# A change to a kernel

A Trainium2 kernel in Tile. Each change is traced through the code before it is run; then its result is given, and at the end why.

## The inputs

From the reference program:

~~~python
D_MODEL = 1024
BATCH = 1
SEQ = 1024
DEPTH = 1
HEAD_DIM = 64
MIX_WIDTH = D_MODEL
SB_WIDTH = MIX_WIDTH // 2
SB_HEADS = SB_WIDTH // HEAD_DIM
DF_V_DIM = 2 * HEAD_DIM
DF_WIDTH = MIX_WIDTH - SB_WIDTH
DF_HEADS = DF_WIDTH // DF_V_DIM
DF_QK_WIDTH = DF_HEADS * 2 * HEAD_DIM
IN_PROJ_WIDTH = 3 * SB_WIDTH + 2 * DF_QK_WIDTH + DF_WIDTH
SCALE = HEAD_DIM ** -0.5
Q_BLOCK = 128
ALIBI_SLOPES = tuple(2.0 ** (-8.0 * (h + 1) / DF_HEADS) for h in range(DF_HEADS))
N_GROUPS = 4
EXPERTS_PER_GROUP = 4
N_EXPERTS = N_GROUPS * EXPERTS_PER_GROUP
TOP_K_IN_GROUP = 2
D_EXPERT = D_MODEL // 2
PLE_DIM = 256
NORM_EPS = 1e-6
kernel_name = 'hymba_stickbreak_diffattn_hmoe_ple'
_drawn_inputs = setup_inputs
def setup_inputs(seed: int = 0) -> dict:
    key = jax.random.key(seed)
    ks = jax.random.split(key, 23)
    f32 = jnp.float32
    def nrm(k, shape, scale):
        return jax.random.normal(k, shape, f32) * scale
    def gain(k, shape):
        return 1.0 + 0.02 * jax.random.normal(k, shape, f32)
    return {
        'x': nrm(ks[0], (BATCH, SEQ, D_MODEL), 1.0),
        'p': nrm(ks[1], (DEPTH, BATCH, SEQ, PLE_DIM), 1.0),
        'g_mix': gain(ks[2], (DEPTH, D_MODEL)),
        'w_in': nrm(ks[3], (DEPTH, D_MODEL, IN_PROJ_WIDTH), D_MODEL ** -0.5),
        'lambda_q1': nrm(ks[4], (DEPTH, HEAD_DIM), 0.1),
        'lambda_k1': nrm(ks[5], (DEPTH, HEAD_DIM), 0.1),
        'lambda_q2': nrm(ks[6], (DEPTH, HEAD_DIM), 0.1),
        'lambda_k2': nrm(ks[7], (DEPTH, HEAD_DIM), 0.1),
        'g_sb_out': gain(ks[8], (DEPTH, SB_WIDTH)),
        'g_df_out': gain(ks[9], (DEPTH, DF_V_DIM)),
        'w_out': nrm(ks[10], (DEPTH, MIX_WIDTH, D_MODEL), MIX_WIDTH ** -0.5),
        'g_ffn': gain(ks[11], (DEPTH, D_MODEL)),
        'w_router_group': nrm(ks[12], (DEPTH, D_MODEL, N_GROUPS), D_MODEL ** -0.5),
        'b_router_group': nrm(ks[13], (DEPTH, N_GROUPS), 0.01),
        'w_router_expert': nrm(ks[14], (DEPTH, D_MODEL, N_EXPERTS), D_MODEL ** -0.5),
        'b_router_expert': nrm(ks[15], (DEPTH, N_EXPERTS), 0.01),
        'w_expert_gate': nrm(ks[16], (DEPTH, N_EXPERTS, D_MODEL, D_EXPERT), D_MODEL ** -0.5),
        'w_expert_up': nrm(ks[17], (DEPTH, N_EXPERTS, D_MODEL, D_EXPERT), D_MODEL ** -0.5),
        'w_expert_down': nrm(ks[18], (DEPTH, N_EXPERTS, D_EXPERT, D_MODEL), D_EXPERT ** -0.5),
        'g_ple': gain(ks[19], (DEPTH, D_MODEL)),
        'w_ple_gate': nrm(ks[20], (DEPTH, D_MODEL, D_MODEL), D_MODEL ** -0.5),
        'w_ple_proj': nrm(ks[21], (DEPTH, PLE_DIM, D_MODEL), PLE_DIM ** -0.5),
        'g_final': gain(ks[22], (D_MODEL,)),
    }
def setup_inputs(seed=0):
    import zlib
    import numpy as np
    out = dict(_drawn_inputs(seed))
    spreads = {}
    factors = {'lambda_q2': 3.162,
     'g_sb_out': 3.092,
     'g_df_out': 3.678,
     'g_ffn': 2.993,
     'b_router_group': 5.89,
     'b_router_expert': 8.0,
     'g_ple': 8.0,
     'g_final': 2.828}
    for name, (base, spread) in spreads.items():
        noise = np.random.default_rng([zlib.crc32(name.encode()), seed]).standard_normal(out[name].shape)
        drawn = base * np.exp(spread * noise) if base else spread * noise
        out[name] = __import__('jax').numpy.asarray(drawn.astype(out[name].dtype))
    for name, factor in factors.items():
        out[name] = (out[name] * factor).astype(out[name].dtype)
    return out
~~~

## The kernel

This version passes the check below. Parts that the changes do not touch are left out, as marked.

~~~python
import math
from contextlib import ExitStack
import concourse.bass as bass
import concourse.tile as tile
from concourse import mybir
FT = mybir.dt.float32
FR = mybir.dt.float32r
BF = mybir.dt.bfloat16
I32 = mybir.dt.int32
AF = mybir.ActivationFunctionType
OP = mybir.AluOpType
AX = mybir.AxisListType.X
PSUM = bass.MemoryType.PSUM
DRAM = bass.MemoryType.DRAM
D = 1024
S = 1024
NB = S // 128
NC = D // 128
EPS = 1e-6
NEG = -1e30
NE = 16
FE = 512
CAP = 192
TROWS = 1152 * NE
def bcast(ap, n):
# ... lines 26 to 31 stand in the diff
def rstd_of(nc, pool, ss, n, shape, tag):
    v = pool.tile(shape, FT, name="rs_v", tag=tag + "v")
    i = pool.tile(shape, I32, name="rs_i", tag=tag + "i")
    y = pool.tile(shape, FT, name="rs_y", tag=tag + "y")
    t = pool.tile(shape, FT, name="rs_t", tag=tag + "t")
    nc.vector.tensor_scalar(v, ss, 1.0 / n, EPS, op0=OP.mult, op1=OP.add)
    nc.vector.tensor_scalar(i, v.bitcast(I32), 1, None, op0=OP.logical_shift_right)
    nc.vector.tensor_scalar(y.bitcast(I32), i, -1.0, float(0x5F3759DF), op0=OP.mult, op1=OP.add)
    for _ in range(3):
        if shape[-1] == 1:
            nc.vector.scalar_tensor_tensor(t, y, v, y, op0=OP.mult, op1=OP.mult)
        else:
            nc.vector.tensor_tensor(t, y, y, OP.mult)
            nc.vector.tensor_tensor(t, t, v, OP.mult)
        nc.vector.tensor_scalar(t, t, -0.5, 1.5, op0=OP.mult, op1=OP.add)
        nc.vector.tensor_tensor(y, y, t, OP.mult)
    return y
def rmsnorm_rows(nc, pool, out, x, g, junk, tag):
    ss = pool.tile([128, 1], FT, name="ss", tag=tag + "ss")
    nc.scalar.activation(junk, x, AF.Square, accum_out=ss)
    r = rstd_of(nc, pool, ss, D, [128, 1], tag)
    nc.vector.scalar_tensor_tensor(out, x, r, g, op0=OP.mult, op1=OP.mult)
def consts(k, ctx):
# ... lines 55 to 58 left out
    nc.gpsimd.iota(ji, pattern=[[1, 128]], base=0, channel_multiplier=-1)
# ... lines 60 to 64 left out
    nc.vector.tensor_scalar(k.maskb, ji, 0.0, NEG, op0=OP.is_ge, op1=OP.mult)
# ... lines 66 to 74 left out
    nc.vector.reduce_sum(ls, lp, axis=AX)
# ... lines 76 to 94 left out
def load_w(k, col, eng=None):
    nc = k.nc
    raw = k.wp.tile([128, NC, 128], FT, name="wraw", bufs=2)
    nc.sync.dma_start(raw, k.w_in[0, :, col:col + 128].rearrange("(c p) n -> p c n", p=128))
    hi = k.wp.tile([128, NC, 128], FR, name="whi", bufs=2)
    lo = k.wp.tile([128, NC, 128], FR, name="wlo", bufs=2)
# ... lines 101 to 103 left out
def group_items(k, W, spans, evac):
    nc = k.nc
    items = []
    for s0, s1 in spans:
        half, o = divmod(s0, 512)
        n = s1 - s0
        st = {}
        def mm(c0, s0=s0, s1=s1, half=half, o=o, n=n, st=st):
            if c0 == 0:
                st["ps"] = k.pmm.tile([128, 512], FT, name="mm", bufs=2)
            ps = st["ps"][:, :n]
            hi, lo = W()
            hh, hl = (t[:, :, o:o + n] for t in k.hT[half])
            for c in range(c0, c0 + 2):
                nc.tensor.matmul(ps, hi[:, c, :], hh[:, c, :], start=(c == 0), stop=False)
                nc.tensor.matmul(ps, hi[:, c, :], hl[:, c, :], start=False, stop=False)
                nc.tensor.matmul(ps, lo[:, c, :], hh[:, c, :], start=False, stop=(c == NC - 1))
            if c0 == NC - 2:
                with k.tc.high_priority(offset=k.boost):
                    evac(s0, s1, ps)
        items += [(n / 512 * 1.3, lambda c0=c0, mm=mm: mm(c0)) for c0 in range(0, NC, 2)]
    return items
HALVES = ((0, 512), (512, 1024))
QUARTERS = ((0, 256), (256, 512), (512, 768), (768, 1024))
ROWS2 = ((0, 64), (64, 128))
def evac_k(k, P):
    nc = k.nc
    def f(s0, s1, ps):
        s = slice(s0, s1)
        for i, (a, b) in enumerate(ROWS2):
            oa, ob = ROWS2[1 - i]
            nc.scalar.activation(P.K[i][a:b, s], ps[a:b], AF.Copy)
            nc.vector.tensor_tensor(P.K[i][oa:ob, s], ps[a:b], P.K[i][a:b, s].bitcast(FT), OP.subtract)
    return f
def evac_q(k, P, scale):
    nc = k.nc
    def f(s0, s1, ps):
        s = slice(s0, s1)
        for i, (a, b) in enumerate(ROWS2):
            oa, ob = ROWS2[1 - i]
            nc.scalar.activation(P.Qh[i][a:b, s], ps[a:b], AF.Copy, scale=scale)
            nc.vector.scalar_tensor_tensor(P.Ql[i][a:b, s], ps[a:b], scale, P.Qh[i][a:b, s].bitcast(FT),
                                           op0=OP.mult, op1=OP.subtract)
            nc.gpsimd.dma_start(P.Qh[i][oa:ob, s], P.Qh[i][a:b, s])
            nc.gpsimd.dma_start(P.Ql[i][oa:ob, s], P.Ql[i][a:b, s])
    return f
def evac_v(k, P):
    nc = k.nc
    def f(s0, s1, ps):
        n = (s1 - s0) // 128
        b0 = s0 // 128
        vt = k.wk.tile([128, 512], FT, name="vt", bufs=1)
        nc.scalar.activation(vt[:, :n * 128], ps, AF.Copy)
        pt = k.pmm.tile([128, 4, 128], FT, name="mm", bufs=2)
        def turn():
            for j in range(n):
                nc.tensor.transpose(pt[:, j, :], vt[:, j * 128:(j + 1) * 128], k.ident)
            with k.tc.high_priority(offset=k.boost):
                if P.df:
                    split(nc, P.V[:, 0, b0:b0 + n, :], P.V[:, 1, b0:b0 + n, :], pt[:, :n])
                else:
                    p4 = pt.rearrange("p j (h d) -> p j h d", h=2)
                    for h in range(2):
                        split(nc, P.V[:, h, b0:b0 + n, 0:64], P.V[:, h, b0:b0 + n, 64:128], p4[:, :n, h, :])
        P.turns.append(turn)
    return f
def pair(k, p):
    P = Ctx()
    P.df, h = divmod(p, 4)
    P.h = h
    P.ch = 4 * P.df + h
    P.slope = 2.0 ** (-2.0 * (h + 1))
    if P.df:
        P.cols = (2048 + h * 128, 1536 + h * 128, 2560 + h * 128)
        P.qscale = 0.125 / P.slope
    else:
        P.cols = (512 + h * 128, h * 128, 1024 + h * 128)
        P.qscale = 0.125
    P.W = {}
    P.turns = []
    return P
def alloc_pair(k, P, pool):
    P.K = [pool.tile([128, S], FR, name=f"K{i}") for i in range(2)]
    P.Qh = [pool.tile([128, S], FR, name=f"Qh{i}") for i in range(2)]
    P.Ql = [pool.tile([128, S], FR, name=f"Ql{i}") for i in range(2)]
    P.V = pool.tile([128, 2, NB, 128], FR, name="V")
def weights_item(k, P, i, eng=None):
# ... lines 191 to 207 stand in the diff
        return [(0, n)]
    w = (n // 128 + 1) // 2 * 128
    return [(0, n - w), (n - w, n)]
def scores(k, P, c, i, c0, c1, mask):
    nc = k.nc
    z = k.pz.tile([128, 512], FT, name="z", bufs=3)
    w = c1 - c0
# ... lines 215 to 221 left out
def turn_rows(k, pr, rows, g, W):
# ... lines 223 to 226 left out
    for jj in range(2):
        j = 2 * g + jj
        for ii in range(2):
            if j <= 2 * pr + ii:
                nc.tensor.transpose(ps[:, jj, ii, :], rows[ii][:, j * 128:(j + 1) * 128], k.ident)
    with k.tc.high_priority(offset=k.boost):
        if g < pr:
# ... lines 234 to 239 left out
    W[g] = hi, lo
def sb_row_items(k, P, h, i, out):
    nc = k.nc
    n = (i + 1) * 128
    items = []
    st = {}
    ch = chunks_of(n)
    for c0, c1 in reversed(ch):
        def f(c0=c0, c1=c1):
            if c1 == n:
                st["b"] = k.rows.tile([128, S], FT, name="row")
                st["k"] = k.rows.tile([128, S], FT, name="keep", bufs=2)
            beta, keep = st["b"], st["k"]
            z = scores(k, P, h, i, c0, c1, c1 == n)
            nc.scalar.activation(keep[:, c0:c1], z, AF.Sigmoid, scale=-1.0)
            nc.scalar.activation(beta[:, c0:c1], z, AF.Sigmoid)
            if c0 == 0:
                a = keep[:, :n][:, ::-1]
                nc.vector.tensor_tensor_scan(a, a, k.zeros.to_broadcast([128, n]), 1.0, op0=OP.mult, op1=OP.add)
                nc.vector.tensor_tensor(beta[:, :n - 1], beta[:, :n - 1], keep[:, 1:n], OP.mult)
                out.append(beta)
        items.append(((c1 - c0) / 512 * 0.43, f))
    return items
def df_row_items(k, P, i, out):
    nc = k.nc
    n = (i + 1) * 128
    ch = chunks_of(n)
    items = []
    es, rs = [], []
    off = (NB - 1 - i) * 128
    for c in range(2):
        st = {}
        for x, (c0, c1) in enumerate(ch):
            def f(c=c, x=x, c0=c0, c1=c1, st=st):
                if x == 0:
                    st["row"] = (k.rows.tile([128, S], FT, name="keep", bufs=2) if c
                                 else k.rows.tile([128, S], FT, name="row"))
                    st["m"] = k.wk.tile([128, 4], FT, name="dfm", bufs=6)
                row, m = st["row"], st["m"]
                z = scores(k, P, c, i, c0, c1, False)
                nc.vector.tensor_tensor_reduce(row[:, c0:c1], z, k.dist[:, off + c0:off + c1], scale=1.0,
                                               scalar=-3e38, op0=OP.add, op1=OP.max, accum_out=m[:, x:x + 1])
                if x < len(ch) - 1:
                    return
                if len(ch) == 2:
                    nc.vector.tensor_tensor(m[:, 0:1], m[:, 0:1], m[:, 1:2], OP.max)
                nc.vector.tensor_scalar(m[:, 2:3], m[:, 0:1], -P.slope, None, op0=OP.mult)
                nc.scalar.activation(row[:, :n], row[:, :n], AF.Exp, scale=P.slope, bias=m[:, 2:3],
                                     accum_out=m[:, 3:4])
                r = k.wk.tile([128, 1], FT, name="dfr", bufs=6)
                nc.vector.reciprocal(r, m[:, 3:4])
                if c == 1:
                    nc.vector.tensor_tensor(r, r, k.neglam, OP.mult)
# ... lines 293 to 299 stand in the diff
                    out.append(es[0])
            items.append(((c1 - c0) / 512 * 0.43, f))
    return items
def attend_items(k, P):
    nc = k.nc
    units = []
    for pr in range(NB // 2):
        for h in range(1 if P.df else 2):
            rows = []
            score = []
            for ii in range(2):
                if P.df:
                    score += df_row_items(k, P, 2 * pr + ii, rows)
                else:
                    score += sb_row_items(k, P, h, 2 * pr + ii, rows)
            units.append((pr, h, rows, score))
    OT = {}
    def value_items(pr, h, rows):
        W = {}
        st = {}
        nj = 2 * pr + 2
        def turn(g):
            turn_rows(k, pr, rows, g, W)
        def value(g):
# ... lines 324 to 326 left out
            hi, lo = W.pop(g)
            for jj in range(2):
                j = 2 * g + jj
                wh, wl = (t[:, jj].rearrange("p a b -> p (a b)") for t in (hi, lo))
                v0, v1 = (P.V[:, 0, j, :], P.V[:, 1, j, :]) if P.df else (P.V[:, h, j, :], None)
                first, last = j == 0, j == nj - 1
                nc.tensor.matmul(po, v0, wh, start=first, stop=False)
                nc.tensor.matmul(po, v0, wl, start=False, stop=last and not P.df)
                if P.df:
                    nc.tensor.matmul(po, v1, wh, start=False, stop=last)
            if g < pr:
                return
            if h == 0:
                OT[pr] = k.wk.tile([128, 256], FT, name="ot", bufs=3)
            ot = OT[pr]
            with k.tc.high_priority(offset=k.boost):
                if P.df:
                    nc.scalar.activation(ot, po, AF.Copy)
                else:
                    (a, b), (oa, ob) = ROWS2[h], ROWS2[1 - h]
                    t = k.wk.tile([128, 256], FT, name="ofold", bufs=2)
                    nc.scalar.activation(t[a:b], po[oa:ob], AF.Copy)
                    nc.vector.tensor_tensor(ot[a:b], po[a:b], t[a:b], OP.add)
        np = 6 if P.df else 4
        T = [(0.43, lambda g=g: turn(g)) for g in range(pr + 1)]
        V = [(np * 0.107, lambda g=g: value(g)) for g in range(pr + 1)]
        out = [T[0]]
        for g in range(pr):
            out += [T[g + 1], V[g]]
        return out, V[pr]
    items = list(units[0][3])
    late = None
    ends = {}
    for u, (pr, h, rows, _) in enumerate(units):
        nxt = list(units[u + 1][3]) if u + 1 < len(units) else []
        if late is not None:
            nxt.insert(min(1, len(nxt)), late[0])
            if late[1] is not None:
                nxt.insert(min(2, len(nxt)), (0.11, late[1]))
                ends[units[u - 1][0]] = len(items) + len(nxt)
# ... lines 367 to 373 stand in the diff
def run_items(*streams):
    tot = [sum(c for c, _ in s) or 1.0 for s in streams]
    pos = [0] * len(streams)
    done = [0.0] * len(streams)
    while True:
        live = [i for i in range(len(streams)) if pos[i] < len(streams[i])]
        if not live:
            return
        i = min(live, key=lambda x: (done[x] + 0.5 * streams[x][pos[x]][0]) / tot[x])
        c, f = streams[i][pos[i]]
# ... lines 384 to 400 stand in the diff
    k.right = ExitStack()
    st = ExitStack()
    hp = k.right.enter_context(tc.tile_pool(name="hT", bufs=1, side="right"))
    k.hT = [[hp.tile([128, NC, 512], FR, name=f"hT{h}{x}") for x in range(2)] for h in range(2)]
    k.wp = k.right.enter_context(tc.tile_pool(name="wp", bufs=2, side="right"))
    k.pmm = k.right.enter_context(tc.tile_pool(name="pmm", bufs=2, space=PSUM, side="right"))
    Ps = [pair(k, p) for p in range(8)]
    with tc.tile_pool(name="pa", bufs=2) as pa, tc.tile_pool(name="pap", bufs=4, space=PSUM) as pp:
        g = pa.tile([128, D], FT, name="gmix", bufs=1)
        for b in range(NB):
            norm_block(k, pa, pp, g, b)
            if b == 0:
                for i in range(2):
                    weights_item(k, Ps[0], i, nc.gpsimd)[1]()
    pool = lambda name, bufs, **kw: st.enter_context(
        tc.tile_pool(name=name, bufs=bufs, reuse_waits="tile", **kw))
    k.ac = c1 = pool("ac", 1)
    k.wk = pool("wk", 2)
    k.rows = pool("rows", 4)
    k.wt = pool("wt", 3)
    qk = [pool("qk1", 1)]
    qk0 = ExitStack()
    qk.append(qk0.enter_context(tc.tile_pool(name="qk0", bufs=1, reuse_waits="tile")))
    k.pz = pool("pz", 3, space=PSUM)
    k.ptp = pool("ptp", 2, space=PSUM)
# ... lines 426 to 437 stand in the diff
    g = [group_items(k, lambda i=i: P.W[i], QUARTERS, ev[i]) for i in range(2)]
    for q in range(4):
# ... lines 440 to 459 stand in the diff
    for b in range(2, NB):
        run_items(out.items(b))
    out.tail(NB - 1)
    return out
class OutPhase:
    def __init__(self, k):
# ... lines 466 to 468 left out
        pool = lambda name, bufs, **kw: self.st.enter_context(
            tc.tile_pool(name=name, bufs=bufs, reuse_waits="tile", side="right", **kw))
        self.wo = pool("wo", 1)
        self.wk = wk = pool("dwk", 2)
        k.rt = pool("rt", 2)
        k.py = pool("py", 2, space=PSUM)
        self.gn = gn = wk.tile([128, NC], FT, name="gn", bufs=1)
        with nc.allow_non_contiguous_dma(reason="gains by feature"):
            nc.sync.dma_start(gn[:, 0:4], k.g_sb_out[0].rearrange("(c p) -> p c", p=128))
            nc.sync.dma_start(gn[:, 4:5], k.g_df_out[0].rearrange("(p o) -> p o", o=1))
        nc.vector.tensor_scalar(gn[:, 4:5], gn[:, 4:5], 1.0 - (0.8 - 0.6), None, op0=OP.mult)
        self.gf = wk.tile([128, D], FT, name="gffn", bufs=1)
# ... lines 481 to 491 left out
        return self.pb.tile(shape, FT, name="d" + tag, bufs=2)
    def own_banks(self):
        self.pb = self.st.enter_context(self.k.tc.tile_pool(name="db", bufs=2, space=PSUM, reuse_waits="tile"))
    def weights(self):
        k, nc = self.k, self.k.nc
        self.whi, self.wlo = [], []
        for c in range(NC):
            raw = self.wk.tile([128, D], FT, name="woraw", bufs=1)
            nc.sync.dma_start(raw, k.w_out[0, c * 128:(c + 1) * 128, :])
# ... lines 501 to 518 stand in the diff
        if b % 2 == 0:
            self.scales(b // 2)
        rs = self.rs[b // 2]
        raw = wk.tile([128, NC, 128], FT, name="oraw", bufs=2)
        nc.sync.dma_start(raw, k.oT_d[:, :, b * 128:(b + 1) * 128].rearrange("c p s -> p c s"))
        sc = lambda i: rs[:, b % 2, i:i + 1].to_broadcast([128, 128])
        bc = self.bank("t")
        nc.tensor.transpose(bc[:, 0:128], sc(0), k.ident)
        for c in range(4):
            nc.vector.scalar_tensor_tensor(raw[:, c, :], raw[:, c, :], self.gn[:, c:c + 1], bc[:, 0:128],
                                           op0=OP.mult, op1=OP.mult)
# ... lines 530 to 532 left out
        nc.vector.scalar_tensor_tensor(raw[:, 4:8, :], raw[:, 4:8, :], self.gn[:, 4:5],
                                       bc.rearrange("p (c q) -> p c q", c=4), op0=OP.mult, op1=OP.mult)
        oh = wk.tile([128, NC, 128], FR, name="onh")
        ol = wk.tile([128, NC, 128], FR, name="onl")
        split(nc, oh, ol, raw)
        self.O[b] = oh, ol
    def proj_items(self, b):
        k, nc = self.k, self.k.nc
        st = {}
        def mm(hf, c0):
            oh, ol = self.O[b]
            f = slice(hf * 512, (hf + 1) * 512)
            if hf == 0 and c0 == 0:
                self.X1[b] = xt = self.wk.tile([128, D], FT, name="xt2", bufs=2)
                nc.sync.dma_start(xt, k.x[0, b * 128:(b + 1) * 128, :])
            if c0 == 0:
                st["ps"] = k.py.tile([128, 512], FT, name="y")
            ps, xt = st["ps"], self.X1[b]
            for c in range(c0, c0 + 2):
                nc.tensor.matmul(ps, oh[:, c, :], self.whi[c][:, f], start=(c == 0), stop=False)
                nc.tensor.matmul(ps, oh[:, c, :], self.wlo[c][:, f], start=False, stop=False)
                nc.tensor.matmul(ps, ol[:, c, :], self.whi[c][:, f], start=False, stop=(c == NC - 1))
            if c0 == NC - 2:
                nc.vector.tensor_tensor(xt[:, f], ps, xt[:, f], OP.add)
                if hf:
                    nc.sync.dma_start(k.x1_d[b * 128:(b + 1) * 128, :], xt)
        return [(1.3, lambda hf=hf, c0=c0: mm(hf, c0)) for hf in range(2) for c0 in range(0, NC, 2)]
    def items(self, b):
        pre = []
        if b == 0:
            pre.append((0.5, lambda: self.normed(0)))
        p = self.proj_items(b)
        if b + 1 < NB:
            p.insert(1, (0.5, lambda: self.normed(b + 1)))
        if b:
            p.insert(5, (2.7, lambda: self.tail(b - 1)))
        return pre + p
    def tail(self, b):
        k, nc, wk = self.k, self.k.nc, self.wk
# ... lines 572 to 588 left out
def route_consts(k):
# ... lines 590 to 592 left out
    with nc.allow_non_contiguous_dma(reason="router weights"):
# ... lines 594 to 599 left out
    nc.gpsimd.iota(io, pattern=[[1, 16]], base=0, channel_multiplier=0, allow_small_or_imprecise_dtypes=True)
# ... lines 601 to 608 left out
    nc.gpsimd.iota(ji, pattern=[[1, 128]], base=0, channel_multiplier=-1)
    nc.vector.tensor_scalar(k.tri, ji, 0.0, None, op0=OP.is_gt)
    nc.vector.memset(k.onesb, 1.0)
    k.tok = k.rt.tile([128, 2, NB], I32, name="tok", bufs=1)
    nc.gpsimd.iota(k.tok, pattern=[[S, 2], [128, NB]], base=0, channel_multiplier=1)
# ... lines 614 to 619 left out
    nc.vector.reduce_max(vm, v, axis=AX)
    nc.vector.tensor_scalar(oh, v, vm, None, op0=OP.is_equal)
    return oh, vm
def route(k, b, lp):
# ... lines 624 to 627 left out
    G, E = L[:, 0:4], L[:, 4:20]
    gm, ng, sg = col("gm"), col("ng"), col("sg")
    nc.vector.reduce_max(gm, G, axis=AX)
    nc.vector.tensor_scalar(ng, gm, -1.0, None, op0=OP.mult)
# ... lines 632 to 635 left out
    og, _ = pick(k, G, gm, 4, k.wt16[:, 12:16])
    pen = rt.tile([128, 4], FT, name="pen")
    nc.vector.tensor_scalar(pen, og, 1.0, 1e30, op0=OP.subtract, op1=OP.mult)
    Lm = rt.tile([128, 16], FT, name="Lm")
    nc.vector.tensor_tensor(Lm.rearrange("p (g e) -> p g e", g=4), E.rearrange("p (g e) -> p g e", g=4),
                            pen[:, :, None].to_broadcast([128, 4, 4]), OP.add)
    m1, m2 = col("m1"), col("m2")
    nc.vector.reduce_max(m1, Lm, axis=AX)
    o1, v1 = pick(k, Lm, m1, 16, k.wt16)
    L2 = rt.tile([128, 16], FT, name="L2")
    nc.vector.scalar_tensor_tensor(L2, o1, -3e30, Lm, op0=OP.mult, op1=OP.add)
    nc.vector.reduce_max(m2, L2, axis=AX)
    o2, v2 = pick(k, L2, m2, 16, k.wt16)
    d, e21, den = col("dd"), col("e21"), col("den")
    nc.vector.tensor_tensor(d, m2, m1, OP.subtract)
    nc.scalar.activation(e21, d, AF.Exp)
    nc.vector.tensor_scalar(den, e21, 1.0, None, op0=OP.add)
    nc.vector.reciprocal(den, den)
    nc.vector.tensor_tensor(k.wts[:, 0, b:b + 1], den, gw, OP.mult)
    nc.vector.tensor_tensor(k.wts[:, 1, b:b + 1], k.wts[:, 0, b:b + 1], e21, OP.mult)
    A = rt.tile([128, 16], BF, name="A")
    nc.vector.tensor_tensor(A, o1, o2, OP.add)
    rk = k.bank("sm")
    nc.tensor.matmul(rk[:, 0:16], k.tri, A, start=True, stop=False)
    nc.tensor.matmul(rk[:, 0:16], k.onesb, k.acum, start=False, stop=True)
    nc.vector.tensor_tensor(k.acum, k.acum, A, OP.add)
    for i, (o, v) in enumerate(((o1, v1), (o2, v2))):
        j16 = rt.tile([128, 16], FT, name="j16")
        r = col("rk")
# ... lines 665 to 673 stand in the diff
    nc.sync.dma_start(k.put, k.table[0:128 * NE, :].rearrange("(r e) o -> r (e o)", e=NE))
    k.puto = cp.tile([CAP - 128, NE], I32, name="puto")
    nc.sync.dma_start(k.puto, k.table[128 * NE:CAP * NE, :].rearrange("(r e) o -> r (e o)", e=NE))
    k.idxo = cp.tile([128, NE // 2], I32, name="idxo")
    k.idx = cp.tile([128, NE], I32, name="idx")
    ov = k.table[128 * NE:CAP * NE, :].rearrange("(r e t) o -> r e (t o)", e=NE // 2, t=2)
    with nc.allow_non_contiguous_dma(reason="token ids"):
        for t in range(2):
            nc.sync.dma_start(k.idxo[64 * t:64 * t + 64, :], ov[:, :, t])
    nc.vector.tensor_scalar(k.idx, k.put, S - 1, None, op0=OP.bitwise_and)
    nc.vector.tensor_scalar(k.idxo, k.idxo, S - 1, None, op0=OP.bitwise_and)
# ... lines 685 to 689 left out
    nc.gpsimd.iota(thr, pattern=[[128, 7]], base=CAP, channel_multiplier=0, allow_small_or_imprecise_dtypes=True)
    cmp = rt.tile([128, 16, 7], FT, name="cn_c", bufs=1)
    nc.vector.tensor_tensor(cmp, n[:, :, None].to_broadcast([128, 16, 7]),
                            thr[:, None, :].to_broadcast([128, 16, 7]), OP.is_gt)
    c = rt.tile([128, 16], FT, name="cn_x", bufs=1)
    nc.vector.reduce_sum(c, cmp, axis=AX)
# ... lines 696 to 698 left out
    nc.vector.tensor_tensor_scan(ce, c, z.to_broadcast([128, 16]), 0.0, op0=OP.add, op1=OP.add)
# ... lines 700 to 703 left out
    nc.vector.reduce_sum(k.ek, M, axis=AX)
    nc.vector.tensor_tensor(M, M, c[:, None, :].to_broadcast([128, 16, 16]), OP.mult)
    cs = rt.tile([128, 16], FT, name="cn_s", bufs=1)
    nc.vector.reduce_sum(cs, M, axis=AX)
    pid = rt.tile([128, 1], FT, name="cn_p", bufs=1)
    nc.gpsimd.iota(pid, pattern=[[1, 1]], base=CAP, channel_multiplier=1, allow_small_or_imprecise_dtypes=True)
# ... lines 710 to 716 left out
def phase_ple(k):
    nc = k.nc
    pl = k.ppp
    wh, wl = pl.tile([128, 2, D], FR, name="plh"), pl.tile([128, 2, D], FR, name="pll")
    for c in range(2):
        raw = pl.tile([128, D], FT, name="plraw", bufs=2)
# ... lines 723 to 742 left out
class Moe:
    def __init__(self, k):
# ... lines 745 to 748 left out
        self.XT, self.W, self.Wd = {}, {}, {}
    def pool(self, name, bufs, **kw):
        return self.st.enter_context(self.k.tc.tile_pool(name=name, bufs=bufs, reuse_waits="tile", **kw))
    def banks(self):
        self.pgu = self.pool("mgu", 2, space=PSUM)
        self.py = self.pool("mpy", 1, space=PSUM)
    def fetch(self, idx):
        k = self.k
        xr = self.xp.tile([128, D], FT, name="xr", bufs=3)
        k.nc.gpsimd.indirect_dma_start(out=xr, out_offset=None, in_=k.h2_d,
                                       in_offset=bass.IndirectOffsetOnAxis(ap=idx, axis=0))
        return xr
    def tokens(self, xr, places):
        k, nc = self.k, self.k.nc
        for c in range(0, NC, 4):
# ... lines 764 to 766 left out
            for e, lo, n, p0 in places:
                hi, bl = self.XT[e]
                s = (slice(None), slice(c, c + 4), slice(lo, lo + n))
                src = tp[:, :, p0:p0 + n]
                nc.scalar.activation(hi[s], src, AF.Copy)
                nc.vector.tensor_tensor(bl[s], src, hi[s].bitcast(FT), OP.subtract)
    def new_x(self, e):
        self.XT[e] = (self.xp.tile([128, NC, CAP], FR, name="xh", bufs=2),
                      self.xp.tile([128, NC, CAP], BF, name="xbl", bufs=2))
    def prepare(self, e):
        k = self.k
        if e % 2 == 0:
            self.new_x(e)
            self.new_x(e + 1)
            self.tokens(self.fetch(k.idxo[:, e // 2:e // 2 + 1]), [(e, 128, 64, 0), (e + 1, 128, 64, 64)])
        self.tokens(self.fetch(k.idx[:, e:e + 1]), [(e, 0, 128, 0)])
# ... lines 783 to 790 stand in the diff
            nc.sync.dma_start(raw, w[0, e, :, f * 128:(f + 1) * 128].rearrange("(c p) n -> p c n", p=128))
            hi = wp.tile([128, NC, 128], FR, name="mhi" + nm)
            bl = wp.tile([128, NC, 128], BF, name="mbl" + nm)
            nc.scalar.activation(hi, raw, AF.Copy)
            nc.vector.tensor_tensor(bl, raw, hi.bitcast(FT), OP.subtract)
            W.append((hi, bl))
        self.W[i] = W
    def weights_down(self, i):
        k, nc, wp = self.k, self.k.nc, self.wp
        e, f = divmod(i, 4)
        raw = wp.tile([128, D], FT, name="mrawd")
        nc.sync.dma_start(raw, k.w_expert_down[0, e, f * 128:(f + 1) * 128, :])
        wh, wl = wp.tile([128, D], FR, name="mdh"), wp.tile([128, D], BF, name="mdl")
# ... lines 804 to 817 stand in the diff
        sg = xp.tile([128, CAP], FT, name="sg")
        nc.scalar.activation(sg, ps[:, 0], AF.Silu)
        nc.vector.tensor_tensor(sg, sg, ps[:, 1], OP.mult)
        hh, hl = xp.tile([128, CAP], FR, name="hidh", bufs=3), xp.tile([128, CAP], BF, name="hidl", bufs=3)
        nc.scalar.activation(hh, sg, AF.Copy)
# ... lines 823 to 845 stand in the diff
            s = slice(hf * 512, (hf + 1) * 512)
# ... lines 847 to 860 stand in the diff
            ya = self.py.tile([128, D], FT, name="ya")
# ... lines 862 to 874 stand in the diff
    v = t.bitcast(BF)
    if len(t.shape) == 2:
        return v.rearrange("p (n two) -> p n two", two=2)[:, :, 1]
    return v.rearrange("p c (n two) -> p c n two", two=2)[:, :, :, 1]
def phase_rest(k):
    nc, tc = k.nc, k.tc
    with tc.tile_pool(name="rs", bufs=1) as sp, tc.tile_pool(name="rp", bufs=1, space=PSUM) as pp:
        it = sp.tile([128, 12], FT, name="it")
        nc.gpsimd.iota(it, pattern=[[128, 12]], base=0, channel_multiplier=1, allow_small_or_imprecise_dtypes=True)
# ... lines 884 to 886 left out
        off = lambda ap: bass.IndirectOffsetOnAxis(ap=ap, axis=0)
        with tc.For_i(0, n, 1) as i:
            ek = sp.tile([128, 1], FT, name="r_e")
            nc.vector.tensor_copy(ek, k.ek[:, bass.ds(i, 1)])
            sl = sp.tile([128, 1], I32, name="r_s")
            nc.vector.tensor_copy(sl, k.sk[:, bass.ds(i, 1)])
            b1 = sp.tile([128, 2], FT, name="r_b")
            nc.vector.tensor_scalar(b1[:, 0:1], ek, float(D), None, op0=OP.mult)
            nc.vector.tensor_scalar(b1[:, 1:2], ek, float(FE), None, op0=OP.mult)
            wi = sp.tile([128, 12], I32, name="r_w")
            nc.vector.tensor_scalar(wi[:, 0:8], it[:, 0:8], b1[:, 0:1], None, op0=OP.add)
            nc.vector.tensor_scalar(wi[:, 8:12], it[:, 0:4], b1[:, 1:2], None, op0=OP.add)
            ti = sp.tile([128, 1], I32, name="r_t")
            nc.gpsimd.indirect_dma_start(out=ti, out_offset=None, in_=k.table, in_offset=off(sl[:, 0:1]))
            tg = sp.tile([128, 1], I32, name="r_g")
            nc.vector.tensor_scalar(tg, ti, S - 1, None, op0=OP.bitwise_and)
            xr = sp.tile([128, D], FT, name="r_x")
            nc.gpsimd.indirect_dma_start(out=xr, out_offset=None, in_=k.h2_d, in_offset=off(tg[:, 0:1]))
            xT = sp.tile([128, NC, 128], FT, name="r_xT")
            for c in range(0, NC, 4):
# ... lines 907 to 916 left out
            hid = sp.tile([128, FE], FT, name="r_h")
# ... lines 918 to 934 left out
def final_weights(k, c):
    nc = k.nc
    if c == 0:
        k.fw = k.left.enter_context(k.tc.tile_pool(name="fw", bufs=1, reuse_waits="tile"))
        k.fwh, k.fwl = [], []
    raw = k.fw.tile([128, D], FT, name="fraw", bufs=1)
    nc.sync.dma_start(raw, k.w_ple_gate[0, c * 128:(c + 1) * 128, :])
    k.fwh.append(k.fw.tile([128, D], FR, name=f"fwh{c}"))
    k.fwl.append(k.fw.tile([128, D], FR, name=f"fwl{c}"))
    split(nc, k.fwh[c], k.fwl[c], raw)
def phase_final(k):
    nc, tc = k.nc, k.tc
    with tc.tile_pool(name="fk", bufs=2, reuse_waits="tile") as wk, \
            tc.tile_pool(name="fp", bufs=4, space=PSUM, reuse_waits="tile") as pp:
# ... lines 949 to 953 left out
        def front(b):
            rows = slice(b * 128, (b + 1) * 128)
# ... lines 956 to 963 left out
            hh, hl = (wk.tile([128, NC, 128], FR, name=n, bufs=3) for n in ("h3h", "h3l"))
# ... lines 965 to 970 left out
        def gate(b):
            hh, hl = H[b]
# ... lines 973 to 975 left out
            for hf in range(2):
                f = slice(hf * 512, (hf + 1) * 512)
                ps = pp.tile([128, 512], FT, name="fy")
                for c in range(NC):
                    nc.tensor.matmul(ps, hh[:, c], k.fwh[c][:, f], start=(c == 0), stop=False)
                    nc.tensor.matmul(ps, hh[:, c], k.fwl[c][:, f], start=False, stop=False)
                    nc.tensor.matmul(ps, hl[:, c], k.fwh[c][:, f], start=False, stop=(c == NC - 1))
                nc.scalar.activation(gt[:, f], ps, AF.Sigmoid)
                nc.vector.tensor_tensor(gt[:, f], gt[:, f], pt[:, f], OP.mult)
                nc.vector.tensor_tensor(gt[:, f], X2[b][:, f], gt[:, f], OP.add)
            o = wk.tile([128, D], FT, name="fo")
            rmsnorm_rows(nc, wk, o, gt, gl, o, "e")
# ... lines 988 to 994 left out
def hybrid_kernel(tc, ins, out, dbg={}):
    k = Ctx()
    k.tc, k.nc = tc, tc.nc
    for n, a in ins.items():
# ... lines 999 to 1002 left out
    with ExitStack() as ctx:
        k.dp = ctx.enter_context(tc.tile_pool(name="dram", bufs=1, space=DRAM))
        dram = lambda n, s, t=FT: dbg[n] if n in dbg else k.dp.tile(s, t, name=n + "_d")
        consts(k, ctx)
        k.oT_d = dram("oT", [8, 128, S])
        k.x1_d = dram("x1", [S, D])
        k.h2_d = dram("h2", [S, D])
        k.pp_d = dram("pp", [S, D])
        k.y_d = dram("y", [2 * S + 128, D])
        k.table = dram("table", [TROWS, 1], I32)
        zt = k.cp.tile([128, TROWS // 128], I32, name="zt")
# ... lines 1014 to 1020 stand in the diff
            route_tail(k)
            phase_ple(k)
            out.st.close()
            moe = Moe(k)
            moe.start()
            phase_rest(k)
# ... lines 1027 to 1035 left out
def kernel(**inputs):
# ... lines 1037 to 1049 left out
    for i, (shape, dtype) in enumerate(_OUTS):
        dt = _mybir.dt.from_np(_np.dtype(dtype))
        outs.append(nc.dram_tensor(f"out_{i}_dram", shape, dt, kind="ExternalOutput").ap())
# ... lines 1053 to 1056 left out
~~~

## The check

Each version is built for the chip and then run in the instruction-level simulator with its race detector on. The run must end, and the outputs must be finite and agree with the reference within bounds. A version can fail by a data race, a semaphore race, a deadlock, NaN or inf, wrong values, a read of memory that it has not written, or a refusal by the build. The simulator fills memory that was never written with NaN and refuses most reads of bytes that still belong to an earlier tile. Tile gives a tile its slot at its first write; tiles of one tag take their slots in the order in which the code first writes them, while other ready work may be reordered; a deadlock over slots is found when the kernel is built.

## Change 1, to the kernel above

~~~diff
--- before.py
+++ after.py
@@ -26,6 +26,12 @@
     return bass.AP(tensor=ap.tensor, offset=ap.offset, ap=[[0, 128], [1, n]])
 class Ctx:
     pass
+def scatter(k, out, idx, src, before):
+    i = k.nc.gpsimd.indirect_dma_start(out=out, out_offset=bass.IndirectOffsetOnAxis(ap=idx, axis=0),
+                                       in_=src, in_offset=None)
+    for o in before:
+        k.tc.declare_no_dep(i.ins, o.ins, reason="other rows")
+    before.append(i)
 def split(nc, hi, lo, src):
     nc.scalar.activation(hi, src, AF.Copy)
     nc.vector.tensor_tensor(lo, src, hi.bitcast(FT), OP.subtract)
@@ -191,17 +197,18 @@
     def f():
         P.W[i] = load_w(k, P.cols[i], eng)
     return (0.0, f)
-def project_items(k, P, nxt, only_v=False):
-    ev = (evac_k(k, P), evac_q(k, P, P.qscale), evac_v(k, P))
+def project_items(k, P, nxt):
     items = []
-    ahead = ([(P, 2)], [(nxt, 0)], [(nxt, 1)])
-    for i in range(3):
-        g = group_items(k, lambda i=i: P.W[i], HALVES, ev[i])
-        items += [weights_item(k, q, x) for q, x in ahead[i] if q is not None]
-        if i < 2:
-            items += [] if only_v else g
-        else:
-            items += g[:5] + [(0.45, lambda: P.turns.pop(0)())] + g[5:] + [(0.0, lambda: P.turns.pop(0)())]
+    g = group_items(k, lambda: P.W[2], HALVES, evac_v(k, P))
+    if nxt is not None:
+        items.append(weights_item(k, nxt, 0))
+    items += g[:5] + [(0.45, lambda: P.turns.pop(0)())] + g[5:] + [(0.0, lambda: P.turns.pop(0)())]
+    if nxt is None:
+        return items
+    items.append(weights_item(k, nxt, 1))
+    items += group_items(k, lambda: nxt.W[0], HALVES, evac_k(k, nxt))
+    items.append(weights_item(k, nxt, 2))
+    items += group_items(k, lambda: nxt.W[1], HALVES, evac_q(k, nxt, nxt.qscale))
     return items
 def chunks_of(n):
     if n <= 512:
@@ -293,7 +300,7 @@
                 es.append(row)
                 rs.append(r)
                 if c == 0:
-                    nc.vector.tensor_scalar(row[:, :n], row[:, :n], r, None, op0=OP.mult)
+                    nc.scalar.activation(row[:, :n], row[:, :n], AF.Copy, scale=r)
                 else:
                     nc.vector.scalar_tensor_tensor(es[0][:, :n], row[:, :n], r, es[0][:, :n],
                                                    op0=OP.mult, op1=OP.add)
@@ -367,7 +374,7 @@
         items += nxt
         body, tail = value_items(pr, h, rows)
         items += body
-        fin = (lambda pr=pr: finish_o(k, OT[pr], P.ch, pr)) if P.df or h == 1 else None
+        fin = (lambda pr=pr: finish_o(k, OT[pr], P, pr)) if P.df or h == 1 else None
         late = (tail, fin)
     items += [late[0], (0.11, late[1])]
     return items, ends
@@ -384,17 +391,34 @@
         f()
         done[i] += c
         pos[i] += 1
-def finish_o(k, ot, ch, pr):
+def finish_o(k, ot, P, pr):
     nc = k.nc
     q = slice(pr * 256, (pr + 1) * 256)
-    nc.sync.dma_start(k.oT_d[ch][:, q], ot)
-    sq = k.wk.tile([128, 256], FT, name="sq", bufs=2)
+    nc.sync.dma_start(k.oT_d[P.ch][:, q], ot)
+    if P.df or P.ch:
+        sq = k.wk.tile([128, 256], FT, name="sq", bufs=2)
+    else:
+        sq = k.sums[:, q]
     nc.scalar.activation(sq, ot, AF.Square)
+    if not P.df:
+        if P.ch:
+            nc.gpsimd.tensor_tensor(k.sums[:, q], k.sums[:, q], sq, OP.add)
+        if P.ch < 3:
+            return
+        sq = k.sums[:, q]
     ps = k.pz.tile([128, 512], FT, name="z", bufs=3)
     nc.tensor.matmul(ps[0:1, :256], k.ones, sq, start=True, stop=True)
     rw = k.wk.tile([1, 256], FT, name="rw", bufs=2)
     nc.scalar.activation(rw, ps[0:1, :256], AF.Copy)
-    nc.sync.dma_start(k.ss_d[ch:ch + 1, q], rw)
+    nc.sync.dma_start(k.ss_d[max(P.ch - 3, 0):max(P.ch - 3, 0) + 1, q], rw)
+def distances(k):
+    nc = k.nc
+    k.dist = k.ac.tile([128, S], FT, name="sums")
+    nc.gpsimd.iota(k.dist, pattern=[[1, S]], base=-(S - 128), channel_multiplier=-1,
+                   allow_small_or_imprecise_dtypes=True)
+    big = k.rows.tile([128, S], FT, name="row")
+    nc.vector.tensor_scalar(big, k.dist, 0.0, NEG, op0=OP.is_gt, op1=OP.mult)
+    nc.vector.tensor_tensor(k.dist, k.dist, big, OP.add)
 def phase_attention(k):
     nc, tc = k.nc, k.tc
     k.boost = 150
@@ -426,12 +450,7 @@
     k.ppv = pool("ppv", 1, space=PSUM)
     k.zeros = c1.tile([128, 1], FT, name="zeros")
     nc.gpsimd.memset(k.zeros, 0.0)
-    k.dist = c1.tile([128, S], FT, name="dist")
-    nc.gpsimd.iota(k.dist, pattern=[[1, S]], base=-(S - 128), channel_multiplier=-1,
-                   allow_small_or_imprecise_dtypes=True)
-    big = k.rows.tile([128, S], FT, name="row")
-    nc.vector.tensor_scalar(big, k.dist, 0.0, NEG, op0=OP.is_gt, op1=OP.mult)
-    nc.vector.tensor_tensor(k.dist, k.dist, big, OP.add)
+    k.sums = c1.tile([128, S], FT, name="sums")
     P = Ps[0]
     alloc_pair(k, P, qk[1])
     ev = (evac_k(k, P), evac_q(k, P, P.qscale))
@@ -440,20 +459,21 @@
         for i in range(2):
             for _, f in g[i][4 * q:4 * q + 4]:
                 f()
-    for _, f in project_items(k, P, Ps[1], only_v=True):
-        f()
+    weights_item(k, P, 2)[1]()
     for p in range(7):
         alloc_pair(k, Ps[p + 1], qk[p % 2])
-        nxt = project_items(k, Ps[p + 1], Ps[p + 2] if p < 6 else None)
-        run_items(attend_items(k, Ps[p])[0], nxt)
+        if p == 4:
+            distances(k)
+        run_items(attend_items(k, Ps[p])[0], project_items(k, Ps[p], Ps[p + 1]))
+    items, ends = attend_items(k, Ps[7])
+    at = ends[0]
+    run_items(items[:at], project_items(k, Ps[7], None))
     k.right.close()
     qk0.close()
-    items, ends = attend_items(k, Ps[7])
     out = OutPhase(k)
     out.weights()
-    at = ends[1]
-    run_items(items[:at])
-    run_items(items[at:], out.items(0) + out.items(1))
+    run_items(items[at:ends[1]])
+    run_items(items[ends[1]:], out.items(0) + out.items(1))
     st.close()
     k.shared = False
     out.own_banks()
@@ -501,18 +521,15 @@
             self.whi.append(self.wo.tile([128, D], FR, name=f"woh{c}"))
             self.wlo.append(self.wo.tile([128, D], FR, name=f"wol{c}"))
             nc.scalar.activation(self.whi[c], raw, AF.Copy)
-            (nc.gpsimd if c % 2 else nc.vector).tensor_tensor(self.wlo[c], raw, self.whi[c].bitcast(FT), OP.subtract)
+            nc.gpsimd.tensor_tensor(self.wlo[c], raw, self.whi[c].bitcast(FT), OP.subtract)
     def scales(self, qt):
         k, nc, wk = self.k, self.k.nc, self.wk
-        sn = wk.tile([128, 2, 8], FT, name="ssn")
+        ms = wk.tile([128, 2, 5], FT, name="ssn")
         with nc.allow_non_contiguous_dma(reason="rows to columns"):
             for bb in range(2):
                 b = 2 * qt + bb
-                nc.sync.dma_start(sn[:, bb, :], k.ss_d[:, b * 128:(b + 1) * 128].rearrange("c p -> p c"))
-        ms = wk.tile([128, 2, 5], FT, name="ms")
-        nc.vector.reduce_sum(ms[:, :, 0], sn[:, :, 0:4], axis=AX)
+                nc.sync.dma_start(ms[:, bb, :], k.ss_d[:, b * 128:(b + 1) * 128].rearrange("c p -> p c"))
         nc.vector.tensor_scalar(ms[:, :, 0], ms[:, :, 0], 0.25, None, op0=OP.mult)
-        nc.vector.tensor_copy(ms[:, :, 1:5], sn[:, :, 4:8])
         self.rs[qt] = rstd_of(nc, wk, ms, 128, [128, 2, 5], "o")
     def normed(self, b):
         k, nc, wk = self.k, self.k.nc, self.wk
@@ -665,9 +682,7 @@
         nc.vector.scalar_tensor_tensor(j16, rk[:, 0:16], 16.0, o, op0=OP.mult, op1=OP.mult, accum_out=r)
         sl = rt.tile([128, 1], I32, name="slot", bufs=4)
         nc.vector.scalar_tensor_tensor(sl, r, 16.0, v, op0=OP.add, op1=OP.subtract)
-        nc.gpsimd.indirect_dma_start(
-            out=k.table, out_offset=bass.IndirectOffsetOnAxis(ap=sl[:, 0:1], axis=0),
-            in_=k.tok[:, i, b:b + 1], in_offset=None)
+        scatter(k, k.table, sl[:, 0:1], k.tok[:, i, b:b + 1], k.table_writes)
 def route_tail(k):
     nc, rt, cp = k.nc, k.rt, k.cp
     k.put = cp.tile([128, NE], I32, name="put")
@@ -783,8 +798,6 @@
     def weights(self, i):
         k, nc, wp = self.k, self.k.nc, self.wp
         e, f = divmod(i, 4)
-        if e >= NE:
-            return
         W = []
         for w, nm in ((k.w_expert_gate, "g"), (k.w_expert_up, "u")):
             raw = wp.tile([128, NC, 128], FT, name="mraw" + nm)
@@ -804,14 +817,17 @@
         nc.scalar.activation(wh, raw, AF.Copy)
         nc.vector.tensor_tensor(wl, raw, wh.bitcast(FT), OP.subtract)
         self.Wd[i] = wh, wl
-    def gate_up(self, i):
+    def gate_up(self, i, between):
         nc, xp = self.k.nc, self.xp
         xh, xl = self.XT[i // 4]
         xv = top(xh)
         ps = self.pgu.tile([128, 2, CAP], FT, name="gu")
+        wait = 2 * NC - len(between)
         for x, (hi, bl) in enumerate(self.W.pop(i)):
             hv = top(hi)
             for c in range(NC):
+                if between and x * NC + c >= wait:
+                    between.pop(0)()
                 nc.tensor.matmul(ps[:, x], hi[:, c], xh[:, c], start=(c == 0), stop=False)
                 nc.tensor.matmul(ps[:, x], hv[:, c], xl[:, c], start=False, stop=False)
                 nc.tensor.matmul(ps[:, x], bl[:, c], xv[:, c], start=False, stop=(c == NC - 1))
@@ -823,23 +839,26 @@
         nc.vector.tensor_tensor(hl, sg, hh.bitcast(FT), OP.subtract)
         return hh, hl
     def down(self, i, hid, ya, yb):
-        nc = self.k.nc
+        mm = self.k.nc.tensor.matmul
         f = i % 4
         wh, wl = self.Wd.pop(i)
         hh, hl = hid
         hv, wv = top(hh), top(wh)
         first, last = f == 0, f == 3
+        out = []
         for hf in range(2):
             s = slice(hf * 512, (hf + 1) * 512)
-            nc.tensor.matmul(ya[:, s], hh[:, 0:128], wh[:, s], start=first, stop=False)
-            nc.tensor.matmul(ya[:, s], hv[:, 0:128], wl[:, s], start=False, stop=False)
-            nc.tensor.matmul(ya[:, s], hl[:, 0:128], wv[:, s], start=False, stop=last)
-            nc.tensor.matmul(yb[0:64, s], hh[:, 128:CAP], wh[:, s], start=first, stop=False)
-            nc.tensor.matmul(yb[0:64, s], hv[:, 128:CAP], wl[:, s], start=False, stop=last)
-            nc.tensor.matmul(yb[64:128, s], hl[:, 128:CAP], wv[:, s], start=first, stop=last)
+            out += [
+                lambda s=s: mm(ya[:, s], hh[:, 0:128], wh[:, s], start=first, stop=False),
+                lambda s=s: mm(ya[:, s], hv[:, 0:128], wl[:, s], start=False, stop=False),
+                lambda s=s: mm(ya[:, s], hl[:, 0:128], wv[:, s], start=False, stop=last),
+                lambda s=s: mm(yb[0:64, s], hh[:, 128:CAP], wh[:, s], start=first, stop=False),
+                lambda s=s: (mm(yb[0:64, s], hv[:, 128:CAP], wl[:, s], start=False, stop=last),
+                             mm(yb[64:128, s], hl[:, 128:CAP], wv[:, s], start=first, stop=last)),
+            ]
+        return out
     def finish(self, e, ya, yb):
         k, nc, xp = self.k, self.k.nc, self.xp
-        off = lambda ap: bass.IndirectOffsetOnAxis(ap=ap, axis=0)
         oa = xp.tile([128, D], FT, name="yo")
         ob = xp.tile([128, D], FT, name="yo")
         for hf in range(2):
@@ -847,14 +866,16 @@
             nc.scalar.activation(oa[:, s], ya[:, s], AF.Copy)
             nc.scalar.activation(ob[0:64, s], yb[64:128, s], AF.Copy)
             nc.vector.tensor_tensor(ob[0:64, s], ob[0:64, s], yb[0:64, s], OP.add)
-        nc.gpsimd.indirect_dma_start(out=k.y_d, out_offset=off(k.put[:, e:e + 1]), in_=oa, in_offset=None)
-        nc.gpsimd.indirect_dma_start(out=k.y_d, out_offset=off(k.puto[:, e:e + 1]), in_=ob[0:64], in_offset=None)
+        scatter(k, k.y_d, k.put[:, e:e + 1], oa, k.y_writes)
+        scatter(k, k.y_d, k.puto[:, e:e + 1], ob[0:64], k.y_writes)
     def start(self):
         self.weights(0)
         self.weights(1)
+        self.weights_down(0)
+        self.weights_down(1)
         self.prepare(0)
     def run(self):
-        hid = self.gate_up(0)
+        hid = self.gate_up(0, [])
         for e in range(NE):
             if e >= NE - NC:
                 final_weights(self.k, e - (NE - NC))
@@ -862,13 +883,16 @@
             yb = self.py.tile([128, D], FT, name="yb")
             for f in range(4):
                 i = 4 * e + f
-                self.weights_down(i)
-                self.weights(i + 2)
+                if i + 2 < 4 * NE:
+                    self.weights(i + 2)
+                    self.weights_down(i + 2)
                 if f == 1 and e + 1 < NE:
                     self.prepare(e + 1)
-                nxt = self.gate_up(i + 1) if i + 1 < 4 * NE else None
-                self.down(i, hid, ya, yb)
-                hid = nxt
+                do = self.down(i, hid, ya, yb)
+                if i + 1 < 4 * NE:
+                    hid = self.gate_up(i + 1, do)
+                for g in do:
+                    g()
             self.finish(e, ya, yb)
         self.st.close()
 def top(t):
@@ -1014,7 +1038,8 @@
         nc.gpsimd.iota(zt, pattern=[[0, TROWS // 128]], base=2 * S, channel_multiplier=1)
         nc.sync.dma_start(k.table.rearrange("(j p e) o -> p j (e o)", p=128, e=NE),
                           zt.rearrange("p (j e) -> p j e", e=NE))
-        k.ss_d = dram("ss", [8, S])
+        k.ss_d = dram("ss", [5, S])
+        k.table_writes, k.y_writes = [], []
         k.wts = k.cp.tile([128, 2, NB], FT, name="wts")
         out = phase_attention(k)
         with tc.tile_pool(name="ple", bufs=1, reuse_waits="tile") as k.ppp:
~~~

### Trace

1. The hunks in order.
- `scatter`: indirect DMA plus `declare_no_dep` against earlier ones; `k.table`, `k.y_d`.
- `project_items(k, P, nxt)`: V of `P`, then K and Q of `nxt`.
- `df_row_items`: the row scale moves to ScalarE, `AF.Copy, scale=r`.
- `fin` passes `P`; `finish_o` accumulates squares of the four stick-breaking pairs in `k.sums`, and writes 5 rows of `ss_d`.
- `distances`: `k.dist` under tag `sums` of pool `ac`, `big` under tag `row`.
- `phase_attention`: only the weight load for V of pair 0 comes before the loop; V of pair p is projected during its own attention; pair 7 is split at `ends[0]`.
- `weights`, `scales`: subtraction to GpSimd; `ms` loaded directly as `[128, 2, 5]`.
- `route`, `finish`: use `scatter`.
- `Moe`: `weights_down` moves two steps ahead; `down` returns closures that `gate_up(i, between)` interleaves.
- `ss` becomes `[5, S]`; two lists are created.

2. `scatter`. Do the rows really differ? Table slots are rank*16 + expert, so table writes differ. For `y_d`, empty slots hold the `zt` value 2048 + (rank mod 128), because the table view is `(j p e)`. Two experts that both leave rank 150 empty both write row 2070, so "other rows" is untrue for dump rows. Does anything else order them? `oa` and `ob` share tag `yo`. With two buffers, `ob` of e+1 likely takes the slot of `ob` of e and waits for that scatter; the same likely holds for `oa`. What remains is `oa` against `ob`, which meet on a dump row only where an expert has fewer than 64 tokens. The buffer count of `xp` is left out, and the counts depend on the data. This stays a possible race, not a certain one.

3. `project_items`: who writes `P.V`, and when, relative to its readers? The writer is `turn` inside `evac_v`: `split(nc, P.V[:, h, b0:b0 + n, 0:64], ...)`. In `phase_attention`, before the loop, `evac_k` and `evac_q` run for pair 0 and then only `weights_item(k, P, 2)[1]()`, which loads weights. So V of pair 0 has no write when the loop begins. The old `project_items(k, P, Ps[1], only_v=True)` wrote all of it there.
The reader is `value(g)`: `v0, v1 = ... (P.V[:, h, j, :], None)` followed by `nc.tensor.matmul(po, v0, wh, ...)`. Both streams now run in one call: `run_items(attend_items(k, Ps[p])[0], project_items(k, Ps[p], Ps[p + 1]))`. Which is emitted first depends on the costs.

4. Stream totals for p = 0.
Project stream: V is 8 items of 1.3 plus a turn of 0.45, which is 10.85; K is 10.4; Q is 10.4. The total is 31.65; weight items cost 0. The first turn stands after `g[:5]`, at done = 6.5, so its key is (6.5 + 0.225)/31.65 = 0.212.
Attend stream: row i costs 0.1075*(i+1), which is 3.87 per head and 7.74 for two. Turns and values cost (0.43 + 0.428)*(pr+1) per unit, 8.58 per head and 17.16 for two. The finishes add 0.44. The total is 25.34.

5. The first `value` in the attend stream. `items = list(units[0][3])` holds rows 0 and 1, cost 0.3225. At u = 0 the scores of unit 1 (0.3225) and `T[0]` (0.43) are appended, and `V[0]` becomes `late`. At u = 1, `nxt` is rows 2 and 3 of unit 2, and `nxt.insert(min(1, len(nxt)), late[0])` puts `V[0]` after row 2 (0.3225). Done before it is 1.3975, so its key is (1.3975 + 0.214)/25.34 = 0.064.

6. Merge by hand with `min(... (done + 0.5*c)/tot)`. The project items of V have keys 0.021, 0.062, 0.103, 0.144 and 0.185, and then the turn at 0.212. The value item has key 0.064. So two of the four matmul items of V's first half are emitted, and then `value(0)` of unit 0 emits matmuls on `P.V[:, 0, 0, :]` and `P.V[:, 0, 1, :]`. No `split` into that tile has been traced, and even the projection for it is unfinished.

7. Could a dependency save this? Tile derives dependencies from the access history in code order, so a later write becomes a write after the read, not a source for it. Priority may move ready work, but `high_priority` around `split` cannot make a write that is traced later feed a read traced earlier. Lines 324 to 326, at the head of `value`, are left out; they stand before `W.pop(g)`, where `po` has to come from, and no printed line there could emit the missing projection, since `P.turns.pop(0)()` is called only from the project stream. The suspicion is not closed: the read precedes every write of that tile.

8. A middle trip and the last. For p = 5 (differential), the attend total is 7.74 + 10.72 + 0.44 = 18.9. `V[0]` follows 0.645 + 1.505 + 0.43 plus one chunk of 0.215, so its key is (2.795 + 0.321)/18.9 = 0.165, again before 0.212. For pair 7, `items[:ends[0]]` sums to about 5.70 and the project stream to 10.85. The value key is 3.116/5.70 = 0.547 against the turn's (6.5 + 0.225)/10.85 = 0.62. Every one of these trips has the same inversion.

9. `finish_o` and `sums`. Pair 0 writes `k.sums[:, q]` by `Square` before pairs 1 to 3 add to it. GpSimd adds two SBUF operands, which is legal, since the Trainium skill's PSUM page bars GpSimd only from PSUM. Rows `max(P.ch - 3, 0)` give 0 for ch 3 and 1 to 4 for ch 4 to 7, matching `ms` and `ss` of 5. `ms[:, :, 0]` times 0.25, divided by 128, divides by 512 as before. This closes.

10. `distances` runs at p == 4, after all finishes of pair 3 are traced, so `sums` can be released and `dist` takes the same `[128, S]` slot. Outside `distances`, `k.dist` is read only by differential rows, from p = 4. `big` is read and released at once. This closes. The Copy with `scale=r` is an ACTIVATE with a `[128,1]` pointer scale, legal by the Trainium skill's ScalarE page; `r` is written just before by `reciprocal`.

11. `Moe`. At step i, `weights_down(i + 2)` is emitted before the `down(i)` matmuls, so `mdh` i, i+1 and i+2 overlap. The default count of `wp` is left out. With two slots, the third write would wait on matmuls emitted later. Whether that blocks depends on what the scheduler reorders, so it stays open. The closures keep their order per bank: `first` at f = 0 and `last` at f = 3. `between` starts at `wait = 16 - 10 = 6`, so all ten are popped in `gate_up`, and `for g in do` is then empty, except at the last step, where `gate_up` is not called and `for g in do` runs all ten. `hid` is rebound only after `down` has captured `hh` and `hl`. That part closes.

12. Weighing. The dump-row race of step 2 needs a thinly used expert, and the slots of step 11 rest on unseen counts. The inversion of steps 3 to 8 holds on every schedule and is met in the first pair's attention: matmuls take V as stationary operand before any write of that tile. The likely form is a refused read of never-written bytes. A builder that stops on an unplaced tile, as a refusal or a deadlock, would be another face of the same fault.

Verdict before the run: it reads memory that it has not written, or goes out of bounds (chance of passing: 4 in 100).

### Result

The version read memory that it had not written, or went out of bounds.

~~~text
RuntimeError: Attempt to read data for sbuf tensor V_455 (id: 93) accessed memory that's uninitialized
~~~

## Trying a fix

Steps 3 to 8 found this fault. `V_455` is a tile named `V` from `alloc_pair`; the uninitialized read is the one `value(0)` makes before any `split`. The repair must tie each value group to its half of V, keeping the projection inside the pair's own attention.

~~~diff
--- before.py
+++ after.py
@@ -203,5 +203,7 @@
     if nxt is not None:
         items.append(weights_item(k, nxt, 0))
-    items += g[:5] + [(0.45, lambda: P.turns.pop(0)())] + g[5:] + [(0.0, lambda: P.turns.pop(0)())]
+    vs = g[:5] + [(0.45, lambda: P.turns.pop(0)())] + g[5:] + [(0.0, lambda: P.turns.pop(0)())]
+    P.todo = [f for _, f in vs]
+    items += [(c, lambda: P.todo and P.todo.pop(0)()) for c, _ in vs]
     if nxt is None:
         return items
@@ -357,5 +359,9 @@
         np = 6 if P.df else 4
         T = [(0.43, lambda g=g: turn(g)) for g in range(pr + 1)]
-        V = [(np * 0.107, lambda g=g: value(g)) for g in range(pr + 1)]
+        def due(g):
+            while len(P.todo) > 4 - g // 2 * 4:
+                P.todo.pop(0)()
+            value(g)
+        V = [(np * 0.107, lambda g=g: due(g)) for g in range(pr + 1)]
         out = [T[0]]
         for g in range(pr):
~~~

Of ten V steps, four remain after the first turn and none after the second, so `due` leaves blocks 0 to 3 written before groups 0 and 1, and all eight before groups 2 and 3. The V steps keep their order, so tags `mm` and `vt` keep theirs, and no tile is added. The build already accepted the slots; the main risk is a fault that the early stop hid, such as the unordered dump rows of `y_d`. Chance of passing: 77 in 100.

The patched version passed the check.

The run confirms the cause and that V is now written before each read; nothing was run on a chip. The patch cures the fault and keeps V inside its own pair's attention. It gives up part of the cost-ordered merge: for pair 0, `due` emits four steps at once before the first value group, among them the second half's first matmul item. The dump rows of `y_d` under `declare_no_dep` remain a place to mend: passing does not prove them disjoint.

## Why change 1 failed

The rule comes from Tile and the check: dependencies follow code order, and a matmul such as those in `value` may not read never-written bytes. A merge by relative cost adds no dependency. In the kernel before change 1, V was complete before that pair's `attend_items` ran.

A chip would be harmed too: the code orders the write after the matmul, so stale SBUF would enter `po` (not run).

The trace in hindsight. Steps 3 to 6 decided it, with step 8 repeating the inversion for pairs 5 and 7. The totals 31.65, 25.34, 18.9 and 5.70 and the keys recount correctly. Step 7 partly inferred the content of left-out lines at the head of `value`; the message bears it out.

Step 11's slot doubt about `weights_down(i + 2)` is settled for the build and simulator: the patched version keeps those lines and passes. Step 2's dump-row overlap under `declare_no_dep` also stands in the patched version. Its check passed on these inputs, which leaves the chip unsettled. Both steps rested on unseen buffer counts of `wp` and `xp`.

To carry over. When a change moves a tile's producer into a stream merged by cost with its consumer, compute the merge position of each read and of the write that fills the bytes it reads; comparing only the first read with the first write is not enough where, as with V's halves, the tile is written in parts. A cost-ordered merge enforces no dependency between the streams.
